# A change to a kernel

A Trainium2 kernel in raw Bass for eight cores. Each change is traced through the code before it is run; then its result is given, and at the end why.

## The inputs

From the reference program:

~~~python
D_MODEL = 1024
BATCH = 1
SEQ = 256
DEPTH = 2
CHUNK = 64
N_MIXERS = 2
EPS = 1e-6
NEG_INF = -1e30
SG_BLOCK = 128
SG_GROUPS = 8
SG_HALF = 3 * D_MODEL
SG_GROUP_DIM = SG_HALF // SG_GROUPS
ATT_HEADS = 16
ATT_KV_HEADS = 4
ATT_HEAD_DIM = 64
ATT_GROUP = ATT_HEADS // ATT_KV_HEADS
WINDOW = 128
W_CHUNKS = WINDOW // CHUNK
BAND = W_CHUNKS * CHUNK
REL_BUCKETS = 32
REL_MAX_DIST = 128
PEER_HEADS = 8
PEER_NKEYS = 128
PEER_EXPERTS = PEER_NKEYS * PEER_NKEYS
PEER_TOPK = 16
PEER_DK = 256
PEER_DK_HALF = PEER_DK // 2
PEER_TOKEN_BLOCK = 128
N_A_LAYERS = (DEPTH + 1) // 2
N_B_LAYERS = DEPTH // 2
kernel_name = "hybrid_gmlp_swa_sink_peer"
_drawn_inputs = setup_inputs
def setup_inputs(seed: int = 0) -> dict:
    key = jax.random.key(seed)
    ks = iter(jax.random.split(key, 32))
    def nrm(shape, scale):
        return jax.random.normal(next(ks), shape, jnp.float32) * scale
    D = D_MODEL
    qkv_w = (ATT_HEADS + 2 * ATT_KV_HEADS) * ATT_HEAD_DIM
    return {
        "x": nrm((BATCH, SEQ, D), 1.0),
        "rel_bias": nrm((REL_BUCKETS, ATT_HEADS), 0.5),
        "norm_mix_g": 1.0 + nrm((DEPTH, D), 0.02),
        "norm_ffn_g": 1.0 + nrm((DEPTH, D), 0.02),
        "norm_out_g": 1.0 + nrm((D,), 0.02),
        "sg_w_in": nrm((N_A_LAYERS, D, 2 * SG_HALF), D ** -0.5),
        "sg_b_in": nrm((N_A_LAYERS, 2 * SG_HALF), 0.02),
        "sg_ln_g": 1.0 + nrm((N_A_LAYERS, SG_HALF), 0.02),
        "sg_ln_b": nrm((N_A_LAYERS, SG_HALF), 0.02),
        "sg_w_s": nrm((N_A_LAYERS, SG_GROUPS, SG_BLOCK, SG_BLOCK), SG_BLOCK ** -0.5),
        "sg_b_s": 1.0 + nrm((N_A_LAYERS, SG_GROUPS, SG_BLOCK), 0.02),
        "sg_w_out": nrm((N_A_LAYERS, SG_HALF, D), SG_HALF ** -0.5),
        "sg_b_out": nrm((N_A_LAYERS, D), 0.02),
        "att_w_qkv": nrm((N_B_LAYERS, D, qkv_w), D ** -0.5),
        "att_b_qkv": nrm((N_B_LAYERS, qkv_w), 0.02),
        "att_sinks": nrm((N_B_LAYERS, ATT_HEADS), 0.5),
        "att_w_o": nrm((N_B_LAYERS, ATT_HEADS * ATT_HEAD_DIM, D), (ATT_HEADS * ATT_HEAD_DIM) ** -0.5),
        "att_b_o": nrm((N_B_LAYERS, D), 0.02),
        "peer_w_query": nrm((DEPTH, D, PEER_HEADS * PEER_DK), D ** -0.5),
        "peer_b_query": nrm((DEPTH, PEER_HEADS * PEER_DK), 0.02),
        "peer_sub_keys": nrm((DEPTH, PEER_HEADS, 2, PEER_NKEYS, PEER_DK_HALF), PEER_DK_HALF ** -0.5),
        "peer_u": nrm((DEPTH, PEER_EXPERTS, D), D ** -0.5),
        "peer_v": nrm((DEPTH, PEER_EXPERTS, D), PEER_TOPK ** -0.5),
    }
def setup_inputs(seed=0):
    import zlib
    import numpy as np
    out = dict(_drawn_inputs(seed))
    spreads = {}
    factors = {'norm_ffn_g': 7.975,
     'norm_out_g': 23.535,
     'sg_ln_g': 9.944,
     'sg_ln_b': 10.501,
     'sg_b_s': 8.764,
     'att_b_qkv': 17.845,
     'att_sinks': 23.055,
     'att_b_o': 15.491,
     'peer_b_query': 8.075,
     'sg_b_out': 4.469,
     'rel_bias': 4.946}
    for name, (base, spread) in spreads.items():
        noise = np.random.default_rng([zlib.crc32(name.encode()), seed]).standard_normal(out[name].shape)
        drawn = base * np.exp(spread * noise) if base else spread * noise
        out[name] = __import__('jax').numpy.asarray(drawn.astype(out[name].dtype))
    for name, factor in factors.items():
        out[name] = (out[name] * factor).astype(out[name].dtype)
    return out
~~~

## The kernel

This version passes the check below. Parts that the changes do not touch are left out, as marked.

~~~python
from contextlib import ExitStack
import concourse.bass as bass
from concourse import mybir
F32 = mybir.dt.float32
F32R = mybir.dt.float32r
U32 = mybir.dt.uint32
ACT = mybir.ActivationFunctionType
ALU = mybir.AluOpType
AX = mybir.AxisListType
CORES = 8
P = 128
D = 1024
T = 256
CHUNK = 64
OWN = CHUNK
COPIES = P // OWN
DC = D // P
# ... lines 18 to 34 left out
PEER_HEADS = 8
KEYS = 128
EXPERTS = KEYS * KEYS
TOPK = 16
# ... lines 39 to 78 left out
QUARTER = D // COPIES
SLOTS = [PEER_HEADS * TOPK, PEER_HEADS * TOPK // COPIES]
UNITS = [n // TOPK for n in SLOTS]
SLOT0 = [0, SLOTS[0]]
# ... lines 83 to 101 left out
N_WIN, N_EXT, N_FFN0, N_MIX1, N_FFN1, N_OUT = range(6)
class Count:
    def __init__(self, eng, sem):
        self.eng, self.sem, self.n = eng, sem, 0
    def add(self, ins):
        ins.then_inc(self.sem, 1)
        self.n += 1
    def wait(self, but=0):
        self.eng.wait_ge(self.sem, self.n - but)
# ... lines 111 to 113 left out
def build(nc, a, out):
    with ExitStack() as ctx:
        def sem(name):
            return ctx.enter_context(nc.semaphore(name))
# ... lines 118 to 140 left out
        KB = 1024
# ... lines 142 to 161 left out
        dot = take("dot", [P, SLOTS[0]])
        act_v = take("act_v", [P, SLOTS[0]])
# ... lines 164 to 166 left out
        rstd = take("rstd", [P, 6])
# ... lines 168 to 187 left out
        hT, kv_bias, out_bias_q, gain_q = within(
            h0, h0 + 11 * KB, ("hT", [P, DC, P], F32), ("kv_bias", [P, HALF], F32), ("out_bias_q", [P, QUARTER], F32),
            ("gain_q", [P, QUARTER], F32))
# ... lines 191 to 198 left out
        work, cand, rest, spare, top_v, top_i, cand_v, cand_i, cand_ij, idx_ab, copies, aq_bias = within(
            u0, u0 + 9 * KB, ("work", [P, 2, TOPK, TOPK], F32), ("cand", [P, TOPK * TOPK], F32),
            ("rest", [P, TOPK * TOPK], F32), ("spare", [P, 2, KEYS], F32), ("top_v", [P, 2, TOPK], F32),
            ("top_i", [P, 2, TOPK], U32), ("cand_v", [P, TOPK], F32), ("cand_i", [P, TOPK], U32),
            ("cand_ij", [P, 2, TOPK], U32), ("idx_ab", [P, 2, TOPK], F32), ("copies", [P, COPIES, P], F32),
            ("aq_bias", [P, QUARTER], F32))
        g0 = region(9 * KB)
        bias_bc, = within(g0, g0 + 9 * KB, ("bias_bc", [P, V_GROUPS - PRESET, HALF], F32))
        gb, = within(g0, g0 + 9 * KB, ("gb", [P, GB, 2, GROUP_DIM], F32))
        scores, q_sb, qT, mask = within(g0, g0 + 9 * KB, ("scores", [P, SCORED, 2, KEYS], F32), ("q_sb", [P, 2, HEAD_COLS], F32),
                                        ("qT", [P, 2, 2, P], F32), ("mask", [P, P], F32))
        e0 = region(UV * 8 * KB)
        e1 = cursor[0]
        w_hi, w_lo = within(e0 + 32 * KB, e1, ("w_hi", [P, RING, D], F32R), ("w_lo", [P, RING, D], F32R))
        uv, = within(e0, e1, ("uv", [P, UV, 2 * D], F32))
        u_sb, v_win, v_ext = within(e0, e0 + 32 * KB, ("u_sb", [P, SG], F32), ("v_win", [P, SG], F32),
                                    ("v_ext", [P, V_HALF], F32))
        x_ext, h_ext, bias_rows, xT, ext_rstd, ext_ssq = within(
            e0, e0 + 12 * KB, ("x_ext", [P, HALF], F32), ("h_ext", [P, HALF], F32),
            ("bias_rows", [P, HALF], F32), ("xT", [P, DC, P], F32),
            ("ext_rstd", [P, EXT], F32), ("ext_ssq", [P, 1], F32))
        tail, = within(e0 + 30 * KB, e0 + 32 * KB, ("tail", [P, HALF], F32))
        kv_sb, kT, aq_sb, aqT, probs, probsT = within(
            e0, e0 + 16 * KB, ("kv_sb", [P, HALF], F32), ("kT", [P, 2, P], F32), ("aq_sb", [P, AQ_COLS], F32),
            ("aqT", [P, PAIRS, P], F32), ("probs", [P, LOGITS, P], F32), ("probsT", [P, LOGITS, P], F32))
        attT, xq, xg = within(e1 - 8 * KB, e1, ("attT", [P, DC, OWN], F32), ("xq", [P, QUARTER], F32),
                              ("xg", [P, QUARTER], F32))
        top, neg_top, total, sink_e = (take(n, [P, LOGITS]) for n in ("top", "neg_top", "total", "sink_e"))
        assert cursor[0] <= nc.sbuf_usable_end, (cursor[0], nc.sbuf_usable_end)
        ps = ctx.enter_context(nc.psum_tensor("ps", [P, 8, HALF], F32))
        ACC = 6
        OWN_ACC = 1
        SUMS = 3
        def half_cut(half):
            return slice(half * HALF, (half + 1) * HALF)
        PIECE = QUARTER // 2
        WO_BANK = (OWN_ACC, 2)
        def piece_cut(piece):
            return slice(piece * PIECE, (piece + 1) * PIECE)
        own_hT = hT[:, 0:PAIRS, :].rearrange("p c (j t) -> p c j t", t=OWN)
        yq = h[:, half_cut(1)]
        idle, active = role[:, 0:1], role[:, 1:2]
        raw_in = [sem(f"raw_in{s}") for s in range(RAW)]
        uv_in = [sem(f"uv_in{s}") for s in range(UV)]
        gb_in = [sem(f"gb_in{s}") for s in range(GB)]
        last_u_in = [sem(f"last_u_in{s}") for s in range(SPLIT)]
        keys1_in = sem("keys1_in")
        tail_set = sem("tail_set")
# ... lines 247 to 252 stand in the diff
        gain1_in = sem("gain1_in")
        pair_at_in = sem("pair_at_in")
        pair_row_done = sem("pair_row_done")
        pair_in = [sem(f"pair_in{s}") for s in range(RAW // 2)]
        x_in = [sem("x_in_win"), sem("x_in_ext")]
        gain_cols_in, xT_done, ext_ssq_done, ext_diag_done, ext_sum_mm, bcast_mm = (
            sem(n) for n in ("gain_cols_in", "xT_done", "ext_ssq_done", "ext_diag_done", "ext_sum_mm", "bcast_mm"))
        (ident_in, token_sum_in, gain_in, bias_rows_in, const_in, ws_rows_in, ws_in, keys_in,
         att_bias_in, att_rows_in, y_out) = (
            sem(n) for n in (
            "ident_in", "token_sum_in", "gain_in", "bias_rows_in", "const_in", "ws_rows_in", "ws_in",
            "keys_in", "att_bias_in", "att_rows_in", "y_out"))
        (hi_done, lo_done, pe_done, consts_set, own_sum_r_done, bias_hi_done, bias_lo_done, ssq_done,
         ssum_done, std_done, rstd_done, h_done, tr_done, hT_hi_done, hT_lo_done, hT_ext_done, hT_done,
         v_gelu, u_gelu, ext_stats_done, swap_mm, v_var_done, v_std_done, v_rstd_done, v_hat_done,
         sv_done, us_done, usT_mm, usT_hi_done, usT_lo_done, x_added,
         diag_rstd_done, q_done, qT_mm, qT_done, score_mm, score_done, first_done, unit_done, gate_sub,
         exp_done, dot_done, gelu_done, diag_done, slot_done, half_done, mask_added, rstd_mm, k_mm,
         aq_done, k_done, v_done, aqT_mm, kT_mm, aqT_done, kT_done, logit_mm, neg_top_done, sink_sum,
         prob_exp, probs_done, probsT_mm, probsT_done, pv_mm, attT_done, xq_done, xg_done, xq_ssq_done, out_ssq_done, ssq_mm,
         own_mm, y_done, dve_seq) = (
            sem(n) for n in (
            "hi_done", "lo_done", "pe_done", "consts_set", "own_sum_r_done", "bias_hi_done",
            "bias_lo_done", "ssq_done", "ssum_done", "std_done", "rstd_done", "h_done", "tr_done",
            "hT_hi_done", "hT_lo_done", "hT_ext_done", "hT_done", "v_gelu", "u_gelu", "ext_stats_done",
            "swap_mm", "v_var_done", "v_std_done", "v_rstd_done", "v_hat_done", "sv_done", "us_done", "usT_mm", "usT_hi_done", "usT_lo_done", "x_added",
            "diag_rstd_done", "q_done", "qT_mm", "qT_done", "score_mm", "score_done", "first_done",
            "unit_done", "gate_sub", "exp_done", "dot_done", "gelu_done", "diag_done", "slot_done", "half_done",
            "mask_added", "rstd_mm", "k_mm", "aq_done", "k_done", "v_done", "aqT_mm",
            "kT_mm", "aqT_done", "kT_done", "logit_mm", "neg_top_done", "sink_sum", "prob_exp",
            "probs_done", "probsT_mm", "probsT_done", "pv_mm", "attT_done", "xq_done", "xg_done", "xq_ssq_done", "out_ssq_done",
            "ssq_mm", "own_mm", "y_done", "dve_seq"))
        def ext_rows(g):
            j = g // EXT_GROUPS
            return slice(j * EXT, (j + 1) * EXT)
        def mix_bank(i):
            return (4, 5, 0, 1)[i % 4]
        def slot_place(layer, s):
            n = SLOT0[layer] + s
            return n % UV, n // UV + 1
        HT_AFTER = {N_FFN0: HALVES, N_MIX1: 2 * HALVES, N_FFN1: 2 * HALVES + 2}
        def by_pieces(v, g):
            return v[:].rearrange("p (a c) -> p a c", a=2)[:, :, g * V_PIECE:(g + 1) * V_PIECE]
        def chunk_in(eng, n):
            if n < FIRST:
                eng.wait_ge(raw_in[n], DONE)
            else:
                eng.wait_ge(pair_in[n % RAW // 2], DONE * ((n - FIRST) // RAW + 1))
        block = ctx.enter_context(nc.Block())
        @block.sync
        def _(sp):
            def load_preset(g):
                sp.dma_start(bias_bc[:, g - PRESET, :], a["bias_rows"][ROW_V + g].partition_broadcast(P)).then_inc(
                    bias_bc_in[g - PRESET], DONE)
            sp.dma_start(x[:], a["x_win"]).then_inc(x_in[0], DONE)
            sp.dma_start(ident[:], a["ident"]).then_inc(ident_in, DONE)
            sp.dma_start(gain_cols[:], a["gain_cols"]).then_inc(gain_cols_in, DONE)
            for n in range(FIRST):
                if n == EXT_AT:
                    sp.dma_start(x_ext[:], a["x_ext"]).then_inc(x_in[1], DONE)
                if n == AHEAD:
                    sp.dma_start(pair_at[:], a["pair_at"]).then_inc(pair_at_in, DONE)
                    sp.dma_start(bias_rows[:], a["bias_rows"]).then_inc(bias_rows_in, DONE)
                    sp.dma_start(token_sum[:], a["token_sum"]).then_inc(token_sum_in, DONE)
                if n == PRESETS_AT:
                    load_preset(PRESET)
                sp.dma_start(raw[:, n, :], a["stream"][n]).then_inc(raw_in[n], DONE)
            for g in range(PRESET + 1, V_GROUPS):
                load_preset(g)
            sp.wait_ge(ssq_done, HALVES)
            for half in range(HALVES):
                sp.dma_start(h[:, half_cut(half)], a["bias_rows"][ROW_OUT + half].partition_broadcast(P)).then_inc(
                    out_bias_in, DONE)
            sp.wait_ge(hi_done, LOADS_AFTER)
            for to, name in ((iota, "iota"), (role, "role"), (sink, "sink"), (q_bias, "q_bias")):
                sp.dma_start(to[:], a[name]).then_inc(const_in, DONE)
            for to, name in ((ws, "ws"), (ws_ext, "ws_ext"), (bs, "bs")):
                sp.dma_start(to[:], a[name]).then_inc(ws_in, DONE)
            sp.wait_ge(tail_set, 1)
            sp.dma_start(ws_rows[:], a["ws_rows"]).then_inc(ws_rows_in, DONE)
            sp.dma_start(gain[:], a["ffn0"].partition_broadcast(P)).then_inc(gain_in, DONE)
            sp.wait_ge(bias_set, V_GROUPS - PRESET)
            for i, g in enumerate(GROUP_ORDER):
                if i >= GB:
                    sp.wait_ge(us_done, i - GB + 1)
                sp.dma_start(gb[:, i % GB, :, :].rearrange("p a c -> p (a c)"),
                             a["ln_gb"][g].partition_broadcast(P)).then_inc(gb_in[i % GB], DONE)
            sp.wait_ge(sv_done, SG_GROUPS)
            sp.dma_start(keys[:], a["keys"][0]).then_inc(keys_in, DONE)
            sp.wait_ge(x_added, HALVES)
            for to, name in ((copies, "copies"), (aq_bias, "aq_bias"), (out_bias_q, "out_bias_q"), (kv_bias, "kv_bias"),
                             (gain_q, "gain_q")):
                sp.dma_start(to[:], a[name]).then_inc(att_rows_in, DONE)
            for to, name in ((att_bias, "rel_bias"), (mask, "mask")):
                sp.dma_start(to[:], a[name]).then_inc(att_bias_in, DONE)
# ... lines 348 to 354 stand in the diff
        def _(pool):
            def gather_halves(layer):
                rows = a[f"experts{layer}"].rearrange("e (a d) -> (e a) d", a=2)
                slots = range(SLOTS[layer] - SPLIT, SLOTS[layer])
                def v_half(i):
                    n = SLOT0[layer] + slots[i]
                    pool.indirect_dma_start(uv[:, n % UV, D:2 * D], None, rows, bass.IndirectOffsetOnAxis(
                        expert_uv[:, i, 1:2], 0), bounds_check=2 * EXPERTS - 1, oob_is_err=False).then_inc(uv_in[n % UV], DONE)
                for i, s in enumerate(slots):
                    n = SLOT0[layer] + s
                    pool.wait_ge(slot_done, n - UV + 1)
                    pool.indirect_dma_start(uv[:, n % UV, 0:D], None, rows, bass.IndirectOffsetOnAxis(
                        expert_uv[:, i, 0:1], 0), bounds_check=2 * EXPERTS - 1, oob_is_err=False).then_inc(last_u_in[i], DONE)
                    if i:
                        v_half(i - 1)
                v_half(SPLIT - 1)
            def pair(k):
                n = FIRST + 2 * k
                held = n + 1 - RAW
                if AT_U <= held < SPLITS:
                    pool.wait_ge(lo_done, held + 1)
                elif held >= 0:
                    pool.wait_ge(pe_done, held + 1)
                pool.indirect_dma_start(raw[:, n % RAW:n % RAW + 2, :].rearrange("p a d -> p (a d)"), None, a["pairs"],
                                        bass.IndirectOffsetOnAxis(pair_row[:, k:k + 1], 0),
                                        bounds_check=PAIRS_IN * P - 1, oob_is_err=False).then_inc(
                    pair_in[n % RAW // 2], DONE)
            def gather(layer, s):
                n = SLOT0[layer] + s
                if s == 0:
                    pool.wait_ge(first_done, 2 * layer + 1)
                elif s == 1:
                    pool.wait_ge(first_done, 2 * layer + 2)
                elif s == TOPK // 2 or s % TOPK == 0:
                    pool.wait_ge(unit_done, UNIT0[layer] + s // TOPK + 1)
                if s >= UV:
                    pool.wait_ge(slot_done, n - UV + 1)
                elif layer == 1 and n % UV == UV - 1:
                    pool.wait_ge(own_mm, HALVES)
                pool.indirect_dma_start(uv[:, n % UV, :], None, a[f"experts{layer}"], bass.IndirectOffsetOnAxis(
                    expert[:, s:s + 1], 0), bounds_check=EXPERTS - 1, oob_is_err=False).then_inc(uv_in[n % UV], DONE)
            pool.memset(ones[:], 1.0).then_inc(consts_set, 1)
            pool.memset(eps[:], EPS).then_inc(consts_set, 1)
            pool.memset(tail[:], 0.0).then_inc(tail_set, 1)
            for n in range(FIRST, CLEAR_LATER):
                pool.memset(raw[:, n, :], 0.0).then_inc(pool_cleared, 1)
            pool.wait_ge(raw_in[0], DONE)
# ... lines 402 to 411 left out
            for s in range(SLOTS[0] - SPLIT):
                gather(0, s)
            gather_halves(0)
            for k in range(PAIRS_EARLY + 1, PAIRS_IN):
                pair(k)
                if k == PAIRS_EARLY + RAW // 2 - 1:
                    pool.wait_ge(dot_done, SLOTS[0])
                    pool.dma_start(gain[:, 0:QUARTER], a["ffn1_q"]).then_inc(gain1_in, DONE)
            for s in range(SLOTS[1] - SPLIT):
# ... lines 421 to 423 left out
        def _(act):
            def split_hi(n):
# ... lines 426 to 432 left out
                nc.scalar.activation(w_hi[:, n % RING, :], raw[:, n % RAW, :], ACT.Copy).then_inc(hi_done, 1)
# ... lines 434 to 438 left out
            def norm_root(k, n_sum):
                act.wait_ge(ssum_done, n_sum)
                nc.scalar.activation(std[:, k:k + 1], ssum[:, k:k + 1], ACT.Sqrt, scale=1.0 / D,
                                     bias=eps[:]).then_inc(std_done, 1)
            def evict_hT_hi(half):
                act.wait_ge(xT_done, half + 1)
                blocks = slice(half * HALF_BLOCKS, (half + 1) * HALF_BLOCKS)
                nc.scalar.activation(hT_hi[:, blocks, :], xT[:, blocks, :], ACT.Copy).then_inc(hT_hi_done, 1)
            def query_out(u):
# ... lines 448 to 450 left out
                nc.scalar.activation(q_sb[:, u % 2, 0:HEAD_COLS], ps[:, 2 + u % 2, 0:HEAD_COLS],
                                     ACT.Copy).then_inc(q_done, 1)
# ... lines 453 to 459 left out
            def query_scored(u):
# ... lines 461 to 463 left out
                nc.scalar.activation(scores[:, u % SCORED, :, :].rearrange("p m n -> p (m n)"),
                                     ps[:, u % 2, 0:2 * KEYS], ACT.Copy).then_inc(score_done, 1)
# ... lines 466 to 470 left out
            def experts(layer):
                for s in range(SLOTS[layer]):
# ... lines 473 to 504 left out
            nc.scalar.activation(bias_hl[:], bias_rows[:], ACT.Copy).then_inc(bias_hi_done, 1)
# ... lines 506 to 512 left out
            def preset_v(g):
# ... lines 514 to 516 left out
                nc.scalar.activation(ps[:, bank, :], bias_bc[:, g - PRESET, :], ACT.Copy)
                for j in range(2):
                    rows = slice(j * EXT, (j + 1) * EXT)
                    ins = nc.scalar.activation(ps[rows, bank + 1, 0:V_PIECE],
                                               bias_bc[rows, g - PRESET, j * V_PIECE:(j + 1) * V_PIECE], ACT.Copy)
                ins.then_inc(bias_set, 1)
            def evict_usT(g):
# ... lines 524 to 526 left out
                nc.scalar.activation(usT_hi[:, g % 2, :, :].rearrange("p k t -> p (k t)"),
                                     ps[:, 2 + g % 2, 0:GROUP_DIM], ACT.Copy).then_inc(usT_hi_done, 1)
# ... lines 529 to 531 left out
            for i in range(PER_GROUP * V_GROUPS):
                split_hi(AT_V + i + AHEAD)
                if i == PER_GROUP - 1:
                    act.wait_ge(ext_sum_mm, 1)
                    nc.scalar.activation(ext_rstd[:], ps[:, 3, P:P + EXT], ACT.Sqrt, scale=1.0 / D,
# ... lines 537 to 542 left out
            for i in range(PER_GROUP * V_GROUPS):
# ... lines 544 to 555 left out
                if i == 11:
                    act.wait_ge(v_rstd_done, 1)
                    nc.scalar.activation(v_ext[:], v_ext[:], ACT.Identity, scale=v_rstd[:, 1:2],
# ... lines 559 to 580 left out
            nc.scalar.activation(aqT[:].rearrange("p i t -> p (i t)"), ps[:, 7, 0:AQ_COLS], ACT.Copy).then_inc(
                aqT_done, 1)
            act.wait_ge(kT_mm, 1)
            nc.scalar.activation(kT[:].rearrange("p i k -> p (i k)"), ps[:, 6, 0:2 * P], ACT.Copy).then_inc(kT_done, 1)
            for e in range(2):
                act.wait_ge(neg_top_done, e + 1)
                for i in range(PAIRS):
                    j = e * PAIRS + i
                    nc.scalar.activation(probs[:, j, :], ps[:, 2 + e, i * P:(i + 1) * P], ACT.Exp,
                                         bias=neg_top[:, j:j + 1], accum_out=total[:, j:j + 1]).then_inc(prob_exp, 1)
                act.wait_ge(sink_sum, e + 1)
                some = slice(e * PAIRS, (e + 1) * PAIRS)
                nc.scalar.activation(sink_e[:, some], sink_e[:, some], ACT.Exp).then_inc(prob_exp, 1)
            for e in range(2):
                act.wait_ge(probsT_mm, e + 1)
                nc.scalar.activation(probsT[:, e * PAIRS:(e + 1) * PAIRS, :].rearrange("p j t -> p (j t)"),
                                     ps[:, (4, 6)[e], :], ACT.Copy).then_inc(probsT_done, 1)
            act.wait_ge(pv_mm, 1)
            nc.scalar.activation(attT[:, 0:4, :].rearrange("p m t -> p (m t)"), ps[:, 5, 0:4 * OWN],
                                 ACT.Copy).then_inc(attT_done, 1)
            nc.scalar.preload_act_table(ACT.Sqrt)
            act.wait_ge(xq_done, 2)
            nc.scalar.activation(aq_sb[:], xq[:], ACT.Square, accum_out=ssq[:, N_FFN1, 0:1]).then_inc(xq_ssq_done, 1)
            act.wait_ge(ssq_mm, 1)
            nc.scalar.activation(std[:, N_FFN1:N_FFN1 + 1], ps[:, SUMS, 0:1], ACT.Sqrt, scale=1.0 / D,
                                 bias=eps[:]).then_inc(std_done, 1)
            def own_query_out(u):
                act.wait_ge(pe_done, AT_Q[1] + OWN_CHUNKS * (u + 1))
                if u >= 2:
                    act.wait_ge(qT_mm, PEER_HEADS + u - 1)
                nc.scalar.activation(q_sb[:, u % 2, :], ps[:, (5, 0)[u % 2], 0:HEAD_COLS], ACT.Copy).then_inc(q_done, 1)
            def own_query_scored(u):
                act.wait_ge(score_mm, PEER_HEADS + u + 1)
                nc.scalar.activation(scores[:, u, :, :].rearrange("p m n -> p (m n)"), ps[:, 2, u % 2 * 2 * KEYS:(u % 2 + 1) * 2 * KEYS],
                                     ACT.Copy).then_inc(score_done, 1)
            def own_h(half):
                act.wait_ge(own_mm, half + 1)
                nc.scalar.activation(h[:, half_cut(half)], ps[:, ACC + half, :], ACT.Copy,
                                     scale=rstd[:, N_FFN1:N_FFN1 + 1]).then_inc(h_done, 1)
            own_query_out(0)
            nc.scalar.preload_act_table(ACT.Exp)
            act.wait_ge(rstd_done, N_FFN1 + 1)
            for half in range(HALVES):
                own_h(half)
            own_query_out(1)
            own_query_scored(1)
            gate_exp(1, 0)
            experts(1)
            nc.scalar.preload_act_table(ACT.Sqrt)
            act.wait_ge(slot_done, sum(SLOTS))
            nc.scalar.activation(h[:, half_cut(0)], ps[:, OWN_ACC, 0:QUARTER], ACT.Square,
                                 accum_out=ssq[:, N_OUT, 0:1]).then_inc(out_ssq_done, 1)
# ... lines 633 to 638 stand in the diff
            def split_lo(n):
                if n >= SPLITS:
                    return
                dve.wait_ge(hi_done, n + 1)
                nc.vector.tensor_tensor(w_lo[:, n % RING, :], raw[:, n % RAW, :], w_hi[:, n % RING, :].bitcast(F32),
                                        ALU.subtract).then_inc(lo_done, 1)
            def norm_rstd(k, n_sum):
                if n_sum:
                    dve.wait_ge(ssq_done, HALVES * n_sum)
                    nc.vector.tensor_tensor(ssum[:, k:k + 1], ssq[:, k, 0:1], ssq[:, k, 1:2],
                                            ALU.add).then_inc(ssum_done, 1)
                dve.wait_ge(std_done, k + 1)
                nc.vector.reciprocal(rstd[:, k:k + 1], std[:, k:k + 1]).then_inc(rstd_done, 1)
                dve.wait_ge(rstd_done, k + 1)
            def xT_gain(half):
                dve.wait_ge(tr_done, half + 1)
                blocks = slice(half * HALF_BLOCKS, (half + 1) * HALF_BLOCKS)
                seq.add(nc.vector.tensor_tensor(
                    xT[:, blocks, :], ps[:, half, :].rearrange("p (c t) -> p c t", t=P),
                    gain_cols[:, 0, blocks].unsqueeze(2).broadcast_to([P, HALF_BLOCKS, P]), ALU.mult))
            def evict_hT_lo(half):
                dve.wait_ge(hT_hi_done, half + 1)
                blocks = slice(half * HALF_BLOCKS, (half + 1) * HALF_BLOCKS)
                nc.vector.tensor_tensor(hT_lo[:, blocks, :], xT[:, blocks, :], hT_hi[:, blocks, :].bitcast(F32),
                                        ALU.subtract).then_inc(hT_lo_done, 1)
            def scale_xT(half):
                blocks = slice(half * HALF_BLOCKS, (half + 1) * HALF_BLOCKS)
                nc.vector.tensor_tensor(
                    xT[:, blocks, :], xT[:, blocks, :],
                    ps[:, 3, 0:P].unsqueeze(1).broadcast_to([P, HALF_BLOCKS, P]), ALU.mult).then_inc(xT_done, 1)
            def evict_hT(k, n_tr, half):
                dve.wait_ge(tr_done, n_tr + half)
                blocks = slice(half * HALF_BLOCKS, (half + 1) * HALF_BLOCKS)
                nc.vector.tensor_tensor(
                    hT[:, blocks, :], ps[:, half, :].rearrange("p (c t) -> p c t", t=P),
                    gain_cols[:, k - N_FFN0 + 1, blocks].unsqueeze(2).broadcast_to([P, HALF_BLOCKS, P]),
                    ALU.mult).then_inc(hT_done, 1)
            def add_and_turn(n_half, whole, n_whole, k, n_tr):
                for half in range(HALVES):
                    if half == 0:
                        dve.wait_ge(half_done, n_half)
                    else:
                        dve.wait_ge(whole, n_whole)
                    cut = half_cut(half)
                    nc.vector.tensor_tensor(x[:, cut], x[:, cut], ps[:, ACC + half, :], ALU.add).then_inc(x_added, 1)
                    evict_hT(k, n_tr, half)
            def rstd_on_diagonal(k):
                nc.vector.tensor_scalar(rstd_diag[:], ident[:], rstd[:, k:k + 1], None, ALU.mult).then_inc(
# ... lines 687 to 693 left out
            def find_indices(k0, k1, among=TOPK):
# ... lines 695 to 700 left out
                seq.add(nc.vector.tensor_tensor(to, to, top_i[:, :, 0:among].unsqueeze(2).broadcast_to(shape), ALU.mult))
            def find_experts(u, k0, k1, among=TOPK):
# ... lines 703 to 705 left out
                return nc.vector.scalar_tensor_tensor(expert[:, u * TOPK + k0:u * TOPK + k1], idx_ab[:, 0, k0:k1],
                                                      float(KEYS), idx_ab[:, 1, k0:k1], ALU.mult, ALU.add)
            def unit_part(layer, u, part):
# ... lines 709 to 713 left out
                if part == 0:
# ... lines 715 to 723 left out
                    if known:
                        seq.wait()
                        seq.link(nc.vector.scalar_tensor_tensor(idx_ab[:, 0, 0:1], top_i[:, 0, 0:1], float(KEYS),
                                                                top_i[:, 1, 0:1], ALU.mult, ALU.add))
# ... lines 728 to 766 left out
                else:
                    seq.link(find_experts(u, 8 if known else 0, TOPK))
                    nc.vector.scalar_tensor_tensor(
                        expert_uv[:], expert[:, SLOTS[layer] - SPLIT:SLOTS[layer]].unsqueeze(2).broadcast_to([P, SPLIT, 2]),
                        2.0, iota[:, 0:2].unsqueeze(1).broadcast_to([P, SPLIT, 2]), ALU.mult, ALU.add).then_inc(unit_done, 1)
            def unit_gate(layer, u):
# ... lines 773 to 775 left out
                seq.link(nc.vector.tensor_scalar(part, part, gate_sum[:, u:u + 1], active, ALU.mult, ALU.mult))
            def experts(layer):
# ... lines 778 to 780 left out
                for s in range(SLOTS[layer]):
                    r, lap = slot_place(layer, s)
                    if s >= SLOTS[layer] - SPLIT:
                        dve.wait_ge(last_u_in[s - SLOTS[layer] + SPLIT], DONE * (layer + 1))
# ... lines 785 to 788 left out
                    nc.vector.tensor_tensor_reduce(gain[:], uv[:, r, 0:D], h[:], 1.0, 0.0, ALU.mult, ALU.add,
# ... lines 790 to 805 left out
                    if s0 + s >= DIAGS:
                        dve.wait_ge(slot_done, s0 + s - DIAGS + 1)
                    nc.vector.tensor_scalar(diag[:, (s0 + s) % DIAGS, 0:cols], spread, act_v[:, s:s + 1],
                                            gate[:, s:s + 1], ALU.mult, ALU.mult).then_inc(diag_done, 1)
            dve.wait_ge(x_in[0], DONE)
            nc.vector.tensor_tensor_reduce(h[:, half_cut(1)], x[:, half_cut(1)], x[:, half_cut(1)], 1.0, 0.0, ALU.mult,
# ... lines 812 to 831 left out
            nc.vector.tensor_scalar(diag[:, 0, :], ident[:], ext_ssq[:], None, ALU.mult).then_inc(ext_diag_done, 1)
# ... lines 833 to 839 left out
            def turn_ext():
                dve.wait_ge(std_done, N_EXT + 1)
                nc.vector.reciprocal(ext_rstd[:], ext_rstd[:]).then_inc(rstd_done, 1)
                dve.wait_ge(rstd_done, N_EXT + 1)
                dve.wait_ge(tr_done, HALVES + 1)
                for c in range(DC):
                    at_col = c % HALF_BLOCKS * P + c // HALF_BLOCKS * EXT
                    ins = nc.vector.scalar_tensor_tensor(hT_ext[:, c, :], ps[:, 2, at_col:at_col + EXT],
                                                         gain_cols[:, 0, c:c + 1], ext_rstd[:], ALU.mult, ALU.mult)
# ... lines 849 to 866 left out
            def gate_u(i):
# ... lines 868 to 874 left out
                seq.link(nc.vector.tensor_tensor(to, ps[:, mix_bank(i), 0:GROUP_DIM], gb[:, i % GB, 0, :], ALU.mult))
                seq.link(nc.vector.scalar_tensor_tensor(to, gb[:, i % GB, 1, :], row_sum[:, g:g + 1], to, ALU.mult,
                                                        ALU.add))
                nc.vector.scalar_tensor_tensor(to, to, bs[:, g:g + 1], u_sb[:, g * GROUP_DIM:(g + 1) * GROUP_DIM],
                                               ALU.add, ALU.mult).then_inc(us_done, 1)
# ... lines 880 to 886 left out
            for i in range(PER_GROUP * V_GROUPS):
# ... lines 888 to 893 left out
                if i == 4:
# ... lines 895 to 899 left out
                    seq.add(nc.vector.tensor_scalar(ext_mean, ext_mean, 0.5, None, ALU.mult))
                    seq.link(nc.vector.scalar_tensor_tensor(ext_gap[:], ext_gap[:], 0.25, ext_gap[:], ALU.mult,
                                                            ALU.mult))
                    nc.vector.scalar_tensor_tensor(v_var[:, 1:2], ext_sum[:, 1:2], 0.5, ext_gap[:], ALU.mult,
                                                   ALU.add).then_inc(v_var_done, 1)
                if i == 8:
                    dve.wait_ge(v_std_done, 1)
                    seq.link(nc.vector.reciprocal(v_rstd[:], v_std[:]))
                    nc.vector.scalar_tensor_tensor(ext_shift[:], ext_mean, -1.0, v_rstd[:, 1:2], ALU.mult,
                                                   ALU.mult).then_inc(v_rstd_done, 1)
                if i == 9:
                    nc.vector.tensor_scalar(v_win[:], v_win[:], win_mean, v_rstd[:, 0:1], ALU.subtract,
                                            ALU.mult).then_inc(v_hat_done, 1)
# ... lines 913 to 932 left out
            def normed(half):
                nc.vector.scalar_tensor_tensor(h[:, half_cut(half)], x[:, half_cut(half)], rstd[:, N_FFN0:N_FFN0 + 1],
                                               gain[:, half_cut(half)], ALU.mult, ALU.mult).then_inc(h_done, 1)
# ... lines 936 to 940 left out
            for m in range(2):
                nc.vector.tensor_tensor(qT[:, 0, m, :], ps[:, 4, m * P:(m + 1) * P], rstd_row[:], ALU.mult).then_inc(
# ... lines 943 to 947 left out
            add_and_turn(2, slot_done, SLOTS[0], N_MIX1, 6)
            norm_rstd(N_MIX1, 3)
            dve.wait_ge(att_rows_in, ATT_ROWS * DONE)
            seq.add(nc.vector.tensor_scalar(aq_bias[:], aq_bias[:], HEAD_DIM ** -0.5, None, ALU.mult))
            dve.wait_ge(rstd_mm, 1)
            seq.link(nc.vector.tensor_scalar(rstd_own[:], ps[:, 6, 2 * P:2 * P + 1], HEAD_DIM ** -0.5, None, ALU.mult))
            nc.vector.scalar_tensor_tensor(aq_sb[:], ps[:, 5, 0:QUARTER], rstd_own[:], aq_bias[:], ALU.mult,
# ... lines 955 to 957 left out
            nc.vector.scalar_tensor_tensor(kv_sb[:, k_cut], ps[:, 4, 0:HALF // 2], rstd[:, N_MIX1:N_MIX1 + 1],
                                           kv_bias[:, k_cut], ALU.mult, ALU.add).then_inc(k_done, 1)
            halves_of = [slice(e * PAIRS, (e + 1) * PAIRS) for e in range(2)]
            for e, some in enumerate(halves_of):
# ... lines 962 to 964 left out
                seq.link(nc.vector.tensor_tensor(top[:, some], top[:, some], sink[:, some], ALU.max))
                nc.vector.tensor_scalar(neg_top[:, some], top[:, some], -1.0, None, ALU.mult).then_inc(neg_top_done, 1)
                nc.vector.tensor_tensor(sink_e[:, some], sink[:, some], top[:, some], ALU.subtract).then_inc(sink_sum, 1)
            dve.wait_ge(pe_done, AT_WO)
            nc.vector.scalar_tensor_tensor(kv_sb[:, v_cut], ps[:, 0, 0:HALF // 2], rstd[:, N_MIX1:N_MIX1 + 1],
                                           kv_bias[:, v_cut], ALU.mult, ALU.add).then_inc(v_done, 1)
            for e, some in enumerate(halves_of):
                dve.wait_ge(prob_exp, (PAIRS + 1) * (e + 1))
                seq.link(nc.vector.tensor_tensor(total[:, some], total[:, some], sink_e[:, some], ALU.add))
                seq.link(nc.vector.reciprocal(total[:, some], total[:, some]))
                for j in range(e * PAIRS, (e + 1) * PAIRS):
                    nc.vector.tensor_scalar(probs[:, j, :], probs[:, j, :], total[:, j:j + 1], None, ALU.mult).then_inc(
                        probs_done, 1)
            dve.wait_ge(pv_mm, 1)
            nc.vector.tensor_copy(attT[:, 4:8, :].rearrange("p m t -> p (m t)"), ps[:, 7, 0:4 * OWN]).then_inc(
                attT_done, 1)
            for piece in range(2):
                if piece == 0:
                    dve.wait_ge(first_piece_mm, 1)
                else:
                    dve.wait_ge(pe_done, AT_Q[1])
                cut = piece_cut(piece)
                nc.vector.tensor_tensor(xq[:, cut], ps[:, WO_BANK[piece], 0:PIECE], out_bias_q[:, cut], ALU.add).then_inc(
                    xq_done, 1)
                dve.wait_ge(tr_done, 8 + piece)
                blocks = slice(piece * PAIRS // 2, (piece + 1) * PAIRS // 2)
                nc.vector.tensor_tensor(
                    own_hT[:, blocks], ps[:, (0, 3)[piece], 0:PIECE].rearrange("p (c j t) -> p c j t", c=PAIRS // 2, t=OWN),
                    gain_cols[:, N_FFN1 - N_FFN0 + 1, :].rearrange("p (j c) -> p c j", c=PAIRS)[:, blocks].unsqueeze(
                        3).broadcast_to([P, PAIRS // 2, COPIES, OWN]), ALU.mult).then_inc(hT_done, 1)
            dve.wait_ge(gain1_in, DONE)
            nc.vector.tensor_tensor(xg[:], xq[:], gain[:, 0:QUARTER], ALU.mult).then_inc(xg_done, 1)
            norm_rstd(N_FFN1, 0)
            rstd_on_diagonal(N_FFN1)
            def own_query_turned(u):
                dve.wait_ge(qT_mm, PEER_HEADS + u + 1)
                if u >= 2:
                    dve.wait_ge(score_mm, PEER_HEADS + u - 1)
                nc.vector.tensor_tensor(
                    qT[:, u % 2, :, :].rearrange("p m (g t) -> p m g t", t=OWN),
                    ps[:, (4, 3)[u % 2], 0:2 * P].rearrange("p (m g t) -> p m g t", m=2, t=OWN),
                    q_bias[:, 1, :].rearrange("p (g u m) -> p u m g", u=UNITS[1], m=2)[:, u].unsqueeze(3).broadcast_to(
                        [P, 2, COPIES, OWN]), ALU.add).then_inc(qT_done, 1)
            own_query_turned(0)
            for part in range(UNIT_PARTS):
                unit_part(1, 0, part)
# ... lines 1011 to 1019 stand in the diff
                nc.tensor.matmul(to, l_hi, r_hi, start=start, stop=False, skip_group_check=True)
                nc.tensor.matmul(to, l_hi, r_lo, start=False, stop=False, skip_group_check=True)
                return nc.tensor.matmul(to, l_lo, r_hi, start=False, stop=stop, skip_group_check=True)
            def keep_busy(times):
                for _ in range(times):
                    nc.tensor.matmul(ps[:, 6, 0:QUARTER], ones[:].broadcast_to([P, P]), ones[:].broadcast_to([P, QUARTER]),
                                     start=True, stop=True, skip_group_check=True)
            def add_bias(to, row, start=False, stop=True):
                select = own_sum_r[:, row:row + 1].broadcast_to([P, P])
                return nc.tensor.matmul(to, select, bias_hl[:], start=start, stop=stop, skip_group_check=True)
            def win_products(n, q, bank):
                pe.wait_ge(lo_done, n + 1)
                for i in range(2):
                    c = 2 * q + i
                    mm = three(ps[:, bank, :], hT_hi[:, c, :], hT_lo[:, c, :], w_hi[:, n % RING, half_cut(i)],
                               w_lo[:, n % RING, half_cut(i)], c == 0 and n < PRESET * PER_GROUP,
                               False)
                mm.then_inc(win_done, 1)
            def ext_cut(j, i=0):
                return slice(i * HALF + j * V_PIECE, i * HALF + (j + 1) * V_PIECE)
            def ext_to(j, bank):
                return ps[j * EXT:(j + 1) * EXT, bank, 0:V_PIECE]
            def ext_products(n, q, bank):
                for i in range(2):
                    c = 2 * q + i
                    for j in range(2):
                        mm = nc.tensor.matmul(ext_to(j, bank), hT_ext[:, c, :], raw[:, n % RAW, ext_cut(j, i)],
                                              start=c == 0 and n < PRESET * PER_GROUP,
                                              stop=False, skip_group_check=True)
                return mm
            def ext_bias(g, bank):
                select = ident[:, ROW_V + g:ROW_V + g + 1].broadcast_to([P, EXT])
                for j in range(2):
                    mm = nc.tensor.matmul(ext_to(j, bank), select, bias_rows[:, ext_cut(j)], start=False,
                                          stop=False, skip_group_check=True)
                return mm
            def transposes(of, done, n_done, half):
                pe.wait_ge(done, n_done + half + 1)
                for i in range(HALF_BLOCKS):
                    c = half * HALF_BLOCKS + i
                    mm = nc.tensor.transpose(ps[:, half, i * P:(i + 1) * P], of[:, c * P:(c + 1) * P], ident[:])
                mm.then_inc(tr_done, 1)
            def quarters(n, bank, l, start, stop):
                chunk_in(pe, n)
                for j in range(COPIES):
                    mm = nc.tensor.matmul(ps[j * OWN:(j + 1) * OWN, bank, 0:QUARTER], l,
                                          raw[:, n % RAW, j * QUARTER:(j + 1) * QUARTER], start=start, stop=stop,
# ... lines 1067 to 1124 left out
            def query1():
# ... lines 1126 to 1166 left out
                def whole(half):
                    pe.wait_ge(xg_done, 1)
                    nc.tensor.matmul(ps[:, ACC + half, :], copies[:, half, :], xg[:], start=True,
# ... lines 1170 to 1175 left out
                nc.tensor.matmul(ps[:, OWN_ACC, 0:QUARTER], ident[:], xq[:], start=True, stop=False, skip_group_check=True)
# ... lines 1177 to 1182 left out
            def experts(layer):
                s0 = SLOT0[layer]
                for s in range(SLOTS[layer]):
                    r, lap = slot_place(layer, s)
                    if s >= SLOTS[layer] - SPLIT:
                        pe.wait_ge(uv_in[r], DONE * lap)
                    pe.wait_ge(diag_done, s0 + s + 1)
                    at_diag, last = (s0 + s) % DIAGS, s == SLOTS[layer] - 1
# ... lines 1191 to 1196 left out
                    else:
                        for j in range(COPIES):
                            mm = nc.tensor.matmul(ps[j * OWN:(j + 1) * OWN, OWN_ACC, 0:QUARTER], diag[:, at_diag, 0:OWN],
                                                  uv[:, r, D + j * QUARTER:D + (j + 1) * QUARTER], start=False, stop=last,
                                                  skip_group_check=True)
                    mm.then_inc(slot_done, 1)
# ... lines 1203 to 1217 left out
                    elif SLOTS[1] - WARM_END <= s < SLOTS[1] - SPLIT:
                        keep_busy(1 + (s == SLOTS[1] - SPLIT - 1))
# ... lines 1220 to 1377 left out
            pe.wait_ge(rstd_done, N_MIX1 + 1)
            pe.wait_ge(att_rows_in, ATT_ROWS * DONE)
            nc.tensor.matmul(ps[:, 6, 2 * P:2 * P + 1], copies[:, 0, :], rstd[:, N_MIX1:N_MIX1 + 1], start=True,
# ... lines 1381 to 1413 left out
            def residual(piece):
                for j in range(COPIES):
                    at_col = j * QUARTER + piece * PIECE
# ... lines 1417 to 1444 left out
            for piece in range(2):
                for m in range(DC):
                    n = AT_WO + m
                    chunk_in(pe, n)
                    for j in range(COPIES):
                        at_col = j * QUARTER + piece * PIECE
# ... lines 1451 to 1462 left out
            pe.wait_ge(out_ssq_done, 1)
            nc.tensor.matmul(ps[:, SUMS, 0:1], token_sum[:], ssq[:, N_OUT, 0:1], start=True, stop=True,
# ... lines 1465 to 1481 left out
def kernel(**inputs):
# ... lines 1483 to 1505 left out
    everyone = {
# ... lines 1507 to 1510 left out
        "aq_bias": np.repeat(b_qkv[:D][q_order].reshape(COPIES, QUARTER), OWN, axis=0),
        "gain_q": np.repeat(w["norm_out_g"].reshape(COPIES, QUARTER), OWN, axis=0),
        "ffn1_q": np.repeat(w["norm_ffn_g"][1].reshape(COPIES, QUARTER), OWN, axis=0),
        "out_bias_q": np.repeat(w["att_b_o"][0].reshape(COPIES, QUARTER), OWN, axis=0),
# ... lines 1515 to 1535 left out
    for core in range(CORES):
        c, own, before, twin = window(core)
# ... lines 1538 to 1574 left out
    out = nc.dram_tensor("y", (P, QUARTER), F32, kind="ExternalOutput").ap()
    build(nc, aps, out)
    r = run_bass_kernel_spmd(nc, maps, core_ids=list(range(CORES)))
    return np.concatenate([r.results[core]["y"].reshape(COPIES, OWN, QUARTER).transpose(1, 0, 2).reshape(OWN, D)
                           for core in range(0, CORES, 2)], axis=0).reshape(1, T, D)
~~~

## The check

Each version is built for the chip and then run in the instruction-level simulator with its race detector on. The run must end, and the outputs must be finite and agree with the reference within bounds. A version can fail by a data race, a semaphore race, a deadlock, NaN or inf, wrong values, a read of memory that it has not written, or a refusal by the build. The simulator fills memory that was never written with NaN and refuses most reads of bytes that still belong to an earlier tile.

## Change 1, to the kernel above

~~~diff
--- before.py
+++ after.py
@@ -247,6 +247,7 @@
         win_done = sem("win_done")
         pool_cleared = sem("pool_cleared")
         out_bias_in = sem("out_bias_in")
+        y_scaled = sem("y_scaled")
         bias_bc_in = [sem(f"bias_bc_in{g}") for g in range(PRESET, V_GROUPS)]
         bias_set = sem("bias_set")
         first_piece_mm = sem("first_piece_mm")
@@ -348,7 +349,7 @@
             sp.wait_ge(score_mm, PEER_HEADS)
             sp.wait_ge(pe_done, AT_WO)
             sp.dma_start(keys[:], a["keys"][1]).then_inc(keys1_in, DONE)
-            sp.wait_ge(y_done, 1)
+            sp.wait_ge(y_done, 2)
             sp.dma_start(out, yq).then_inc(y_out, DONE)
             sp.wait_ge(y_out, DONE)
         @block.gpsimd
@@ -633,6 +634,10 @@
             act.wait_ge(ssq_mm, 2)
             nc.scalar.activation(std[:, N_OUT:N_OUT + 1], ps[:, SUMS, 0:1], ACT.Sqrt, scale=1.0 / D,
                                  bias=eps[:]).then_inc(std_done, 1)
+            act.wait_ge(y_scaled, 1)
+            act.wait_ge(rstd_done, N_OUT + 1)
+            nc.scalar.activation(yq[:, piece_cut(1)], xg[:, piece_cut(1)], ACT.Copy,
+                                 scale=rstd[:, N_OUT:N_OUT + 1]).then_inc(y_done, 1)
         @block.vector
         def _(dve):
             seq = Count(dve, dve_seq)
@@ -1011,9 +1016,12 @@
             own_query_turned(1)
             dve.wait_ge(h_done, 2 * HALVES)
             experts(1)
+            dve.wait_ge(out_ssq_done, 1)
+            nc.vector.tensor_tensor(xg[:], ps[:, OWN_ACC, 0:QUARTER], gain_q[:], ALU.mult).then_inc(y_scaled, 1)
             norm_rstd(N_OUT, 0)
-            nc.vector.scalar_tensor_tensor(yq, ps[:, OWN_ACC, 0:QUARTER], rstd[:, N_OUT:N_OUT + 1], gain_q[:], ALU.mult,
-                                           ALU.mult).then_inc(y_done, 1)
+            dve.wait_ge(y_scaled, 1)
+            nc.vector.tensor_scalar(yq[:, piece_cut(0)], xg[:, piece_cut(0)], rstd[:, N_OUT:N_OUT + 1], None,
+                                    ALU.mult).then_inc(y_done, 1)
         @block.tensor
         def _(pe):
             def three(to, l_hi, l_lo, r_hi, r_lo, start, stop):
~~~

### Trace

1. Hunks, in order.
   - (a) New semaphore `y_scaled`.
   - (b) SP waits `y_done` at 2 instead of 1 before storing `yq`.
   - (c) ACT, after the last `Sqrt`, waits `y_scaled` 1 and `rstd_done` `N_OUT + 1`. It then writes `yq[:, piece_cut(1)]` from `xg` with scale `rstd[:, 5:6]` and increments `y_done`.
   - (d) DVE, after `experts(1)`, waits `out_ssq_done` 1 and writes `xg` from PSUM bank 1 and `gain_q`. After `norm_rstd(N_OUT, 0)` it writes `yq[:, piece_cut(0)]` from `xg` and increments `y_done`. The old single `scalar_tensor_tensor` goes.

2. Shapes. `QUARTER` = 1024/2 = 512 and `PIECE` = 256. `yq` is `h[:, 512:1024]`, from `half_cut(1)` with 512-column halves. DVE therefore writes h columns 512..767 and ACT writes 768..1023. Together they cover exactly what the store reads, and they are disjoint. `xg` is `[P, QUARTER]`, the same shape as `ps[:, OWN_ACC, 0:QUARTER]` and `gain_q`. Slicing an AP again is a form already present, in `own_hT[:, blocks]`.

3. Whose bytes are `xg` at this late point? `within(e1 - 8 * KB, e1, attT, xq, xg)` gives attT 8*64*4 = 2 KiB, xq 2 KiB and xg 2 KiB. So xg sits at e1-4 KiB..e1-2 KiB. `uv` covers e0..e1 in 8 KiB slots, so those bytes are columns D..D+511 of slot UV-1, the v half. Layer 1 gathers into that slot, and PE reads `uv[:, r, D + j * QUARTER:...]` from it. Can the new write land while a PE read or a gather is open? The chain is as follows.
   - DVE `dve.wait_ge(out_ssq_done, 1)` is met only by the ACT Square.
   - ACT issues the Square after `act.wait_ge(slot_done, sum(SLOTS))`.
   - SLOTS is [128, 64], so this is 192, with one increment per expert slot on the last matmul of that slot. Matmuls complete in order, so every v read is over.

4. Gathers into slot UV-1. For ordinary slots one DMA fills the u and v halves. The exact DVE wait for it lies in left-out lines 785-788, but the DVE dot product needs the same DMA. For the last SPLIT slots, PE does `pe.wait_ge(uv_in[r], DONE * lap)` before its matmul, so the v-half DMA precedes `slot_done`. Pool's last gathers are all among the counted slots, and no gather targets a further lap. Nothing is in flight over xg.

5. Earlier accesses under the name `xg`. DVE wrote it, and PE read it in `whole(half)` with `copies`. Pool waits `own_mm` at HALVES before refilling slot UV-1, and those matmuls lie far before `slot_done` 192. No later line wants the old xg value, because `own_h` takes its data from PSUM banks 6 and 7.

6. Bank use. DVE reads bank 1. ACT's Square reads the same bank, and two readers would collide under the Trainium skill's PSUM page, "PSUM — Partial Sum Buffer", since two engines on one bank and quadrant are an error even when both read. Do they overlap? `out_ssq_done` is attached to the Square itself and fires at its completion, so DVE starts afterwards. While DVE reads bank 1, PE writes `ps[:, SUMS, 0:1]`, bank 3, and `keep_busy` would write bank 6. ACT's `Sqrt` reads bank 3. The new ACT Copy reads SBUF only. PE writes to bank 1 ended before `slot_done` 192.

7. Does `out_ssq_done` count 1 name only that Square? The layer-1 attention square uses `xq_ssq_done`, a different semaphore. The only printed increment of `out_ssq_done` is the final Square, and PE already waits for 1. One increment, so threshold 1 has one meaning.

8. `gain_q` bytes. The h0 region holds hT 4 KiB, kv_bias 2, out_bias_q 2 and gain_q 2, which is 10 of 11 KiB, so hT writes do not touch gain_q. It was loaded with `att_rows_in`, and DVE waited `ATT_ROWS * DONE`. The operands of the new `tensor_tensor` are one PSUM input, one SBUF input and an SBUF output, all fp32 and all starting at partition 0. This is legal for VectorE.

9. Read after write on DVE itself. xg is written with `y_scaled`. Then `norm_rstd(N_OUT, 0)` runs, then `dve.wait_ge(y_scaled, 1)`, then the `tensor_scalar`. The reciprocal is followed inside `norm_rstd` by `dve.wait_ge(rstd_done, k + 1)`, here 6. Both the tensor and the pointer scalar have landed by then.

10. ACT side. `act.wait_ge(y_scaled, 1)` orders the xg read. `act.wait_ge(rstd_done, N_OUT + 1)` is a wait at 6. Could 6 be met before the final reciprocal? The printed increments go one per k: `turn_ext` does its own at `N_EXT + 1`, and `norm_rstd` handles the others, each waiting k+1 in order. The sixth is therefore column 5. `ACT.Copy` with a pointer scale is the form in `own_h`. The Trainium skill's ScalarE page states that copy appears in every table set, so following `Sqrt` is harmless.

11. Write after read on h. ACT writes h columns 768..1023, and DVE's dots read all of `h[:]` in `experts(1)`. Each dot feeds act_v, the diag, PE and `slot_done`, and ACT has waited for 192. It has also waited for `y_scaled`, which DVE issues after them. DVE's own write of 512..767 comes behind the same chain. ACT's Square wrote columns 0..511, which are disjoint from yq.

12. `y_done`: two increments, one per engine, and SP waits for 2. Neither order of arrival can satisfy 2 with one missing. The DMA reads yq after both. A wait for the total is not ambiguous.

13. Cycle check.
   - ACT Square → PE ssq matmul → ACT Sqrt (`ssq_mm` 2) → DVE reciprocal → ACT Copy.
   - DVE's scaling needs only the Square, so `y_scaled` does not depend on ACT's later waits.
   - DVE's `std_done` wait at 6 is met by the Sqrt, which precedes ACT's new waits.
   No loop closes. The last line of PE's end lies in the left-out lines 1465-1481, which are unchanged.

14. Values. Before: (ps × rstd) × gain. Now: (ps × gain) × rstd. The product is the same up to fp32 rounding. The sum of squares still comes from bank 1 directly, so gain does not enter the norm. rstd is per partition, as before.

15. Space. No buffer is added, and there is one more semaphore. The printed names, with small rings, likely fit, though RAW and UV are not printed.

16. Weighing. The riskiest new access is the DVE write of `xg` over slot UV-1 of `uv`, together with its read of bank 1 next to ACT's Square. Both are closed by `dve.wait_ge(out_ssq_done, 1)`, which rests on `act.wait_ge(slot_done, sum(SLOTS))`. No fault is found on the printed lines, so the forecast is a pass.

Verdict before the run: it passes the check (chance of passing: 93 in 100).

### Result

The version passed the check. It also gave the right result on a Trainium2 chip.

## Why change 1 passed

A near version failed with a data race:

~~~text
PsumBankConflict: PSUM bank conflict (core 0): Activation READ(ps) and the earlier DVE READ(ps) both use PSUM bank 1, partitions 0-31, and nothing orders them: the earlier instruction is DVE instruction #1127 and engine Activation is only synchronized with DVE instructions through #1126.
Prior Instruction I-4322 : DVE TensorTensor wait:S[slot_done]>=192 out=[dt.float32@xg_144_set:[[512, 128], [1, 512]]] in=[dt.float32@ps_set+512:[[4096, 128], [1, 512]], dt.float32@gain_q_97_set:[[512, 128], [1, 512]]] op=AluOpType.mult  update:S[y_scaled]++1
[cut]
~~~

From that version to this one:

~~~diff
--- before.py
+++ after.py
@@ -1017,5 +1017,5 @@
             dve.wait_ge(h_done, 2 * HALVES)
             experts(1)
-            dve.wait_ge(slot_done, sum(SLOTS))
+            dve.wait_ge(out_ssq_done, 1)
             nc.vector.tensor_tensor(xg[:], ps[:, OWN_ACC, 0:QUARTER], gain_q[:], ALU.mult).then_inc(y_scaled, 1)
             norm_rstd(N_OUT, 0)
~~~

It holds because both readers of PSUM bank 1 at the end are ordered. ACT squares `ps[:, OWN_ACC, 0:QUARTER]` after `slot_done` reaches 192. The change makes DVE read the same bank early, before `norm_rstd(N_OUT, 0)`. In the kernel before the change the DVE read came after the `std_done` wait inside `norm_rstd`, and that `Sqrt` follows the PE sum, which waits for the Square. The early read loses that protection. `dve.wait_ge(out_ssq_done, 1)` restores it, since the increment is attached to the Square.

The near version had `dve.wait_ge(slot_done, sum(SLOTS))` there. That is the condition ACT also waits for, so both engines were released together. Its message names the DVE TensorTensor with `S[slot_done]>=192` and `Activation READ(ps)` on bank 1, with ACT synchronized only through DVE #1126, one short of #1127. The part shown does not print the ACT instruction, but in the printed code the only ACT read of bank 1 that is not finished before `slot_done` reaches 192 is the Square; the `Sqrt` after it reads bank 3. The rule comes from the message and from the Trainium skill's page "PSUM — Partial Sum Buffer": two engines may not use one bank and quadrant at once, even if both only read.

The other risk is `xg` lying over slot `UV - 1` of `uv`. It closes because the Square itself follows `slot_done` 192.

The trace in hindsight. The forecast was right. Step 6 decided it: it asked whether the two bank 1 reads overlap and closed that with the completion increment of the Square, the order whose absence the near version's message reports. Step 3 closed the reuse of `xg` by the same wait: 128 + 64 = 192 slots, and `xg` on columns D..D+511 of slot `UV - 1`. Step 4 for the ordinary slots, step 10 for the earlier `rstd_done` increments and step 13 for the end of PE's stream rested partly on left-out lines, and step 15 on unprinted `RAW` and `UV`. The pass settles these for the simulator; the chip run shows a right result.

To carry over. When a change moves a PSUM read ahead of a chain that used to delay it, check every other engine's access to that bank, reads included. A wait on the last write does not order two readers; one must wait for the other's completion.
